# A change to a kernel

A Trainium2 kernel in raw Bass for eight cores. Each change is traced through the code before it is run; then its result is given, and at the end why.

## The reference

~~~python
import jax, jax.numpy as jnp
from jax import lax
D_MODEL = 4096
BATCH = 4
SEQ = 4096
DEPTH = 1
D_MIX = D_MODEL
W_A = D_MIX // 2
W_B = D_MIX - W_A
CONV_A = 3
CONV_B = 31
D_IN = 4 * W_A + 3 * W_B
SPLITS = (W_A, 2 * W_A, 3 * W_A, 4 * W_A, 4 * W_A + W_B, 4 * W_A + 2 * W_B)
EPS = 1e-6
def _rmsnorm(x, g):
    xf = x.astype(jnp.float32)
    y = xf * lax.rsqrt(jnp.mean(xf * xf, axis=-1, keepdims=True) + EPS)
    return (y * g.astype(jnp.float32)).astype(x.dtype)
def _layernorm(x, g, b):
    xf = x.astype(jnp.float32)
    mu = jnp.mean(xf, axis=-1, keepdims=True)
    xc = xf - mu
    var = jnp.mean(xc * xc, axis=-1, keepdims=True)
    y = xc * lax.rsqrt(var + EPS) * g.astype(jnp.float32) + b.astype(jnp.float32)
    return y.astype(x.dtype)
def _causal_depthwise_conv(u, w):
    k, ch = w.shape
    return lax.conv_general_dilated(
        u, w[:, None, :].astype(u.dtype),
        window_strides=(1,), padding=((k - 1, 0),),
        dimension_numbers=("NWC", "WIO", "NWC"),
        feature_group_count=ch)
def setup_inputs(seed: int = 0) -> dict:
    key = jax.random.key(seed)
    ks = jax.random.split(key, 14)
    f32 = jnp.float32
    x = jax.random.normal(ks[0], (BATCH, SEQ, D_MODEL), f32)
    c = jax.random.normal(ks[1], (BATCH, D_MODEL), f32)
    norm_g = 1.0 + 0.01 * jax.random.normal(ks[2], (DEPTH, D_MODEL), f32)
    w_ada = 0.5 * D_MODEL ** -0.5 * jax.random.normal(ks[3], (DEPTH, D_MODEL, 3 * D_MODEL), f32)
    b_ada = 0.01 * jax.random.normal(ks[4], (DEPTH, 3 * D_MODEL), f32)
    w_in = D_MODEL ** -0.5 * jax.random.normal(ks[5], (DEPTH, D_MODEL, D_IN), f32)
    conv_a_w = CONV_A ** -0.5 * jax.random.normal(ks[6], (DEPTH, CONV_A, W_A), f32)
    conv_b_w = CONV_B ** -0.5 * jax.random.normal(ks[7], (DEPTH, CONV_B, W_B), f32)
    conv_b_b = 0.01 * jax.random.normal(ks[8], (DEPTH, W_B), f32)
    ln_b_g = 1.0 + 0.01 * jax.random.normal(ks[9], (DEPTH, W_B), f32)
    ln_b_b = 0.01 * jax.random.normal(ks[10], (DEPTH, W_B), f32)
    w_out = D_MIX ** -0.5 * jax.random.normal(ks[11], (DEPTH, D_MIX, D_MODEL), f32)
    final_g = 1.0 + 0.01 * jax.random.normal(ks[12], (D_MODEL,), f32)
    return {"x": x, "c": c, "norm_g": norm_g, "w_ada": w_ada, "b_ada": b_ada,
            "w_in": w_in, "conv_a_w": conv_a_w, "conv_b_w": conv_b_w,
            "conv_b_b": conv_b_b, "ln_b_g": ln_b_g, "ln_b_b": ln_b_b,
            "w_out": w_out, "final_g": final_g}
def reference(x, c, norm_g, w_ada, b_ada, w_in, conv_a_w, conv_b_w, conv_b_b,
              ln_b_g, ln_b_b, w_out, final_g):
    c_act = jax.nn.silu(c)
    for l in range(DEPTH):
        mod = c_act @ w_ada[l] + b_ada[l]
        shift, scale, gate = jnp.split(mod, 3, axis=-1)
        h = _rmsnorm(x, norm_g[l]) * (1.0 + scale[:, None, :]) + shift[:, None, :]
        proj = jnp.einsum("bsd,de->bse", h, w_in[l])
        a_b, a_c, a_x, a_z, b_v, b_g, b_z = jnp.split(proj, SPLITS, axis=-1)
        y_a = a_b * _causal_depthwise_conv(a_c * a_x, conv_a_w[l]) * jax.nn.silu(a_z)
        u = b_v * jax.nn.sigmoid(b_g)
        u = _causal_depthwise_conv(u, conv_b_w[l]) + conv_b_b[l]
        y_b = jax.nn.silu(_layernorm(u, ln_b_g[l], ln_b_b[l])) * jax.nn.silu(b_z)
        y = jnp.concatenate([y_a, y_b], axis=-1)
        x = x + gate[:, None, :] * jnp.einsum("bse,ed->bsd", y, w_out[l])
    return _rmsnorm(x, final_g)
~~~

## The kernel

This version passes the check below. Parts that the changes do not touch are left out, as marked.

~~~python
from contextlib import ExitStack
import itertools
import numpy as np
import concourse.bass as bass
import concourse.mybir as mybir
from concourse.bass_utils import run_bass_kernel_spmd
F32 = mybir.dt.float32
BF16 = mybir.dt.bfloat16
ALU = mybir.AluOpType
AF = mybir.ActivationFunctionType
AX = mybir.AxisListType
EPS = 1e-6
CONV_A = 3
CONV_B = 31
HALO = 32
TAPS = 12
TH = 1024
T = 512
STEPS = 7
EARLY = 8
ROWS_AT = 12
W_EARLY = 4
SEGS = ("ab", "ac", "ax", "az", "bv", "bg", "bz")
def build_program(D, NTOK):
    KC = D // 128
    WA = D // 2
    CA = WA // 128
    NH = NTOK // TH
    NG = NTOK // T
    SEG = {sg: i * CA for i, sg in enumerate(SEGS)}
    NW = 3
    NADA = 3
    NSH = 4
    ACH = D // 2
    nc = bass.Bass("TRN2", target_bir_lowering=False, dynamic_dma_scratch_size=8192)
    def din(name, shape):
        return nc.dram_tensor(name, shape, F32, kind="ExternalInput").ap()
# ... lines 38 to 54 left out
    outT = nc.dram_tensor("outT", [KC, 128, NTOK], F32, kind="ExternalOutput").ap()
    zd = nc.dram_tensor("zd", [NH, CA, 128, TH], F32).ap()
    azd = nc.dram_tensor("azd", [NH, CA, 128, TH], F32).ap()
    vd = nc.dram_tensor("vd", [NH, CA, 128, TH], F32).ap()
    yd = nc.dram_tensor("yd", [KC, 128, NTOK], BF16).ap()
    woc = nc.dram_tensor("woc", [KC, 128, KC * 128], BF16).ap()
    loads, units, smalls = [], [], []
    last_unit, last_small, small_in = {}, {}, {}
    def load(what, c):
        loads.append((what, c))
        return len(loads) - 1
    def unit(ld, hf):
        units.append((loads[ld][0], loads[ld][1], hf, ld))
        last_unit[ld] = len(units) - 1
    def small(ld):
        smalls.append((loads[ld][0], loads[ld][1], ld))
        last_small[ld] = len(smalls) - 1
        small_in[len(units) - 1] = len(smalls) - 1
# ... lines 73 to 88 left out
    U_LAST = len(units)
    LN_UNIT = {1: (0, 0), 2: (0, 1)}
# ... lines 91 to 98 left out
    NU = len(units)
    NL = len(loads)
    NO = NG * KC
# ... lines 102 to 108 left out
    def conv_steps(n):
        return CONV_B + 3 if n % 2 == 0 else CONV_B
    ends = list(itertools.accumulate(conv_steps(n) for n in range(2 * CA)))
    plan, before, done = [], [], 0
# ... lines 113 to 126 left out
    with ExitStack() as st:
        def sb(name, shape, dt=F32):
            return st.enter_context(nc.sbuf_tensor(name, shape, dt))
        def sem(name):
            return st.enter_context(nc.semaphore(name))
        hx = sb("hx", [128, KC, TH])
        h16 = hx[:].bitcast(BF16)
        ws = [sb("ws%d" % i, [128, KC, 128], BF16) for i in range(NW)]
        ar = sb("ar", [128, 13384])
# ... lines 136 to 184 left out
        pr = [st.enter_context(nc.psum_tensor("pr%d" % i, [128, TH], F32)) for i in range(3)]
        pm = st.enter_context(nc.psum_tensor("pm", [128, TH], F32))
        def swc(sg, c):
            i = SEGS.index(sg)
            return sw[:, i, c:c + 1]
        def pms(k):
            return pm[:, (k % 2) * T:(k % 2) * T + HALO]
# ... lines 192 to 206 left out
        d_xr = [sem("d_xr%d" % i) for i in range(4)]
        d_out = [sem("d_out%d" % i) for i in range(KC)]
        p_u, p_h, p_o, p_rs, p_ss = (sem(n) for n in ("p_u", "p_h", "p_o", "p_rs", "p_ss"))
        a_c, a_hsq, a_sq0, a_rs = (sem(n) for n in ("a_c", "a_hsq", "a_sq0", "a_rs"))
# ... lines 211 to 218 left out
        v_s2, v_t2, v_ln, v_n, v_yb = (sem(n) for n in ("v_s2", "v_t2", "v_ln", "v_n", "v_yb"))
        v_ox, v_ss, v_so, v_fin = (sem(n) for n in ("v_ox", "v_ss", "v_so", "v_fin"))
        NCONST = 10
        def evac(u):
            sg, c, hf, ld = units[u]
            n = 2 * c + hf + 1
            if sg == "ln":
                return (a_mean, hf + 1) if c == 0 else (v_ln, 3 * hf + 1)
            return {"bg": (a_bt, n), "bv": (v_bv, n), "ac": (a_ac, n), "ax": (v_ax, n), "ab": (v_ab, n),
                    "bz": (a_raw, raw_no.get((sg, c, hf), 0) + 1),
                    "az": (a_raw, raw_no.get((sg, c, hf), 0) + 1)}[sg]
        def small_evac(k):
            sg, c, ld = smalls[k]
            return {"bg": (a_htb, 2 * c + 1), "bv": (v_hbv, 2 * c + 2), "ac": (a_hta, c + 1), "ax": (v_hax, 2 * c + 2),
                    "ab": (v_hab, c + 1), "az": (a_hz, c + 1), "bz": (a_hz, CA + c + 1),
                    "ga0": (a_hga, 2 * c + 1), "ga1": (a_hga, 2 * c + 2)}[sg]
# ... lines 235 to 238 left out
        def program_pe(e):
            def mean_rows(k, src, w):
                if k > 0:
                    e.wait_ge(v_rs, 2 * k - 1)
                for t in range(0, w, T):
                    n = min(T, w - t)
                    ins = e.matmul(pm[:, t:t + n], lhsT=ones[:], rhs=src[:, t:t + n], start=True, stop=True)
                ins.then_inc(p_rs, 1)
            def ln_sums(u):
                sg, which, hf, ld = units[u]
                e.wait_ge(*evac(u - 3))
                if hf == 0:
                    e.wait_ge(v_s2, 2 * CA)
                    src = (s1, s2)[which]
                else:
                    e.wait_ge(v_t2, 2 * CA)
                    src = (t1, t2)[which]
                for t in (0, T):
                    ins = e.matmul(pr[u % 3][:, t:t + T], lhsT=ones[:], rhs=src[:, t:t + T], start=True, stop=True)
                ins.then_inc(p_u, 1)
# ... lines 259 to 289 left out
            def row_sums(g):
                e.wait_ge(v_ss, (KC - 1) * (g + 1))
                e.wait_ge(*small_evac(len(smalls) - 1))
                e.wait_ge(*small_evac(len(smalls) - 2))
                if g >= 2:
                    e.wait_ge(v_so, 2 * (g - 2) + 1)
                e.matmul(pm[:, (g % 2) * T:(g % 2 + 1) * T], lhsT=ones[:], rhs=ss[g % 2], start=True,
                         stop=True).then_inc(p_ss, 1)
# ... lines 298 to 304 left out
            for kc in range(KC):
                e.wait_ge(v_h0, kc + 1)
                for s in range(3):
                    for t in (0, T):
                        ins = e.matmul(pr[s][:, t:t + T], lhsT=ws[s][:, kc, :], rhs=h16[:, kc, t:t + T],
                                       start=(kc == 0), stop=(kc == KC - 1))
                    if kc == KC - 1:
                        ins.then_inc(p_u, 1)
            for u in range(3, NU):
                if units[u][0] == "ln":
                    ln_sums(u)
                else:
                    product(u)
                if u == ROWS_AT:
                    e.wait_ge(v_x1, KC)
                    mean_rows(2, rs, TH)
            for o in range(NO):
                g, d = divmod(o, KC)
                if o < 6:
                    e.wait_ge(*evac(NU - 3 + o // 2))
                else:
                    e.wait_ge(v_ox, o - 5)
                i = NL + o
                e.wait_ge(d_w[i % NW], 16 * (i // NW + 1))
                b = 2 * ((NU + o // 2) % 3) + o % 2
                if o == 0:
                    e.wait_ge(d_ya, 64)
                elif d == 0 and g >= 2:
                    e.wait_ge(d_y[g % 2], 64)
                for kc in range(KC):
                    if o == 0 and kc >= CA:
                        e.wait_ge(v_yb, kc - CA + 1)
                    ins = e.matmul(pr[b // 2][:, (b % 2) * T:(b % 2 + 1) * T], lhsT=ws[i % NW][:, kc, :],
                                   rhs=h16[:, kc, (g % 2) * T:(g % 2 + 1) * T], start=(kc == 0), stop=(kc == KC - 1))
                ins.then_inc(p_o, 1)
                if d == 0 and g > 0:
                    row_sums(g - 1)
            row_sums(NG - 1)
        def program_act(e):
            def rsq(k, dst):
                e.wait_ge(v_rs, 2 * k + 1)
                e.activation(out=dst, in_=dst, func=AF.Sqrt).then_inc(a_rs, 1)
            def store_raw(r):
                sg, c, hf = raws[r]
                e.wait_ge(a_raw, r + 1)
                src = (zst3 if r >= RAW_P3 else zst)[r % 2]
                e.dma_start(out=(zd if sg == "bz" else azd)[hf, c], in_=src).then_inc(d_zs[r % 2], 16)
            def raw(r):
                u = unit_no[raws[r]]
                e.wait_ge(p_u, u + 1)
                if r >= 2:
                    e.wait_ge(d_zs[r % 2], 16 * (r // 2))
                else:
                    e.wait_ge(v_dot, 2 * KC)
                if r in (RAW_P3, RAW_P3 + 1):
                    e.wait_ge(v_conv, NH * CA)
                e.activation(out=(zst3 if r >= RAW_P3 else zst)[r % 2], in_=pr[u % 3][:], func=AF.Copy).then_inc(a_raw, 1)
                if r not in (0, RAW_P3):
                    store_raw(r - 1)
            def shift_part(sg, c, scale=1.0):
                k = small_no[(sg, c)]
                e.wait_ge(p_h, k + 1)
                return e.activation(out=swc(sg, c), in_=pms(k)[:, 1:2], func=AF.Copy, scale=scale)
            def gate_column(half, c):
                k = small_no[("ga%d" % half, c)]
                d = 2 * c + half
                e.wait_ge(p_h, k + 1)
                e.activation(out=mod[:, 2 * KC + d:2 * KC + d + 1], in_=pms(k)[:, 1:2], func=AF.Identity,
                             bias=bada_s[:, 2 * KC + d:2 * KC + d + 1]).then_inc(a_hga, 1)
            def ln_mean(hf):
                u = unit_no[("ln", 0, hf)]
                e.wait_ge(p_u, u + 1)
                if hf == 0:
                    e.wait_ge(v_s2, 2 * CA)
                else:
                    e.wait_ge(v_ln, 3)
                e.activation(out=mean, in_=pr[u % 3][:], func=AF.Copy, scale=1.0 / WA).then_inc(a_mean, 1)
            def ln_root(hf):
                e.wait_ge(v_ln, 3 * hf + 2)
                e.activation(out=lnr, in_=lnr, func=AF.Sqrt).then_inc(a_ln, 1)
            def ln_silu(hf, c):
                n = hf * CA + c
                m = CA + n
                e.wait_ge(d_zl[n % 2], 16 * (n // 2 + 1))
                e.wait_ge(a_hz, CA + c + 1)
                e.activation(out=act_r[n % 2], in_=act_r[n % 2], func=AF.Silu, bias=swc("bz", c)).then_inc(a_z, 1)
                e.wait_ge(v_n, n + 1)
                e.activation(out=vb[m % 2], in_=vb[m % 2], func=AF.Silu, scale=lng[:, c:c + 1],
                             bias=lnb[:, c:c + 1]).then_inc(a_s, 1)
            e.wait_ge(d_c, 16)
            e.activation(out=cbc, in_=cbc, func=AF.Silu).then_inc(a_c, 1)
            e.wait_ge(d_xh, 16)
            e.activation(out=sqh, in_=xh[:], func=AF.Square).then_inc(a_hsq, 1)
            for kc in range(KC):
                e.wait_ge(d_x0[kc // 2], 16)
                if kc == 0:
                    dst = rs
                else:
                    if kc >= 3:
                        e.wait_ge(v_acc, kc - 2)
                    if kc == 1:
                        e.wait_ge(v_hred, 1)
                    dst = xb[kc % 2]
                e.activation(out=dst, in_=hx[:, kc, :], func=AF.Square).then_inc(a_sq0, 1)
            e.wait_ge(d_const, 16 * NCONST)
            e.activation(out=cact[:], in_=c_s[:], func=AF.Silu).then_inc(a_c, 1)
            rsq(0, rsh[:])
            rsq(1, rs)
            for r in range(RAW_P3):
                raw(r)
                if unit_no[raws[r]] == ROWS_AT:
                    rsq(2, rs)
            store_raw(RAW_P3 - 1)
            for c in range(CA):
                shift_part("bg", c, 0.5).then_inc(a_sw, 1)
                e.wait_ge(a_sw, c + 1)
                k = small_no[("bg", c)]
                if c > 0:
                    e.wait_ge(v_hbv, 2 * c)
                e.activation(out=htb[:], in_=pms(k), func=AF.Tanh, scale=0.5, bias=swc("bg", c)).then_inc(a_htb, 1)
                e.wait_ge(a_htb, 2 * c + 1)
                e.activation(out=htb[:], in_=htb[:], func=AF.Identity, bias=ones[:, 0:1]).then_inc(a_htb, 1)
                for hf in range(NH):
                    n = 2 * c + hf
                    u = unit_no[("bg", c, hf)]
                    e.wait_ge(p_u, u + 1)
                    if n >= 2:
                        e.wait_ge(v_ya, n - 1)
                    else:
                        e.wait_ge(v_sdot, 4 * KC)
                    e.activation(out=act_r[hf], in_=pr[u % 3][:], func=AF.Tanh, scale=0.5,
                                 bias=swc("bg", c)).then_inc(a_bt, 1)
                    e.wait_ge(a_bt, n + 1)
                    e.activation(out=act_r[hf], in_=act_r[hf], func=AF.Identity, bias=ones[:, 0:1]).then_inc(a_bg, 1)
                gate_column(0, c)
                gate_column(1, c)
                shift_part("ac", c).then_inc(a_sac, 1)
                e.wait_ge(a_sac, c + 1)
                k = small_no[("ac", c)]
                if c > 0:
                    e.wait_ge(v_hax, 2 * c)
                e.activation(out=hta[:], in_=pms(k), func=AF.Identity, bias=swc("ac", c)).then_inc(a_hta, 1)
                for hf in range(NH):
                    n = 2 * c + hf
                    u = unit_no[("ac", c, hf)]
                    e.wait_ge(p_u, u + 1)
                    e.wait_ge(v_bv, n + 1)
                    e.activation(out=act_r[hf], in_=pr[u % 3][:], func=AF.Identity, bias=swc("ac", c)).then_inc(a_ac, 1)
                shift_part("az", c).then_inc(a_hz, 1)
                e.wait_ge(a_hz, c + 1)
                for hf in range(NH):
                    e.wait_ge(d_az[hf], 16 * (c + 1))
                    e.activation(out=act_r[hf], in_=act_r[hf], func=AF.Silu, bias=swc("az", c)).then_inc(a_az, 1)
            for c in range(CA):
                shift_part("bz", c).then_inc(a_hz, 1)
                raw(RAW_P3 + c)
                if c == 1:
                    ln_mean(0)
                if c == 2:
                    ln_root(0)
                for j in fin_at.get(c, ()):
                    ln_silu(0, j)
            store_raw(len(raws) - 1)
            ln_mean(1)
            ln_root(1)
            def row_root(g):
                e.wait_ge(v_so, 2 * g + 1)
                e.activation(out=rstdo, in_=rstdo, func=AF.Sqrt).then_inc(a_so, 1)
            for o in range(NO):
                g, d = divmod(o, KC)
                if d == 0 and g > 0:
                    row_root(g - 1)
                e.wait_ge(v_ox, o + 1)
                if d == 0:
                    if g >= 2:
                        e.wait_ge(p_ss, g - 1)
                    else:
                        e.wait_ge(v_t2, 2 * CA)
                    dst = ss[g % 2]
                else:
                    k = g * (KC - 1) + d - 1
                    if k >= 2:
                        e.wait_ge(v_ss, k - 1)
                    else:
                        e.wait_ge(p_u, NU)
                    dst = osq[k % 2]
                e.activation(out=dst, in_=hx[:, d, T:2 * T], func=AF.Square).then_inc(a_osq, 1)
                if o in fin_out:
                    ln_silu(1, fin_out[o])
            row_root(NG - 1)
        def program_dve(e):
            own = [0]
            def step(ins):
                own[0] += 1
                ins.then_inc(v_s, 1)
            def after():
                e.wait_ge(v_s, own[0])
            def rstd(k, dst, src):
                e.wait_ge(p_rs, k + 1)
                e.tensor_scalar(out=dst, in0=src, scalar1=1.0 / D, scalar2=EPS, op0=ALU.mult,
                                op1=ALU.add).then_inc(v_rs, 1)
                e.wait_ge(a_rs, k + 1)
                e.reciprocal(out=dst, in_=dst).then_inc(v_rs, 1)
            def conv():
                for n in range(2 * CA):
                    c, hf = divmod(n, 2)
                    u, v = ub[hf], vb[hf]
                    wt = [wB[:, c * CONV_B + k:c * CONV_B + k + 1] for k in range(CONV_B)]
                    e.wait_ge(v_bv, n + 1)
                    if n >= 2:
                        e.wait_ge(d_vs[hf], 16 * c)
                    else:
                        e.wait_ge(d_zs[hf], 16 * (RAW_P3 // 2))
                    after()
                    step(e.tensor_scalar(out=v, in0=u[:, 0:TH], scalar1=wt[0], scalar2=bB[:, c:c + 1], op0=ALU.mult,
                                         op1=ALU.add))
                    yield
                    for k in range(1, CONV_B):
                        after()
                        ins = e.scalar_tensor_tensor(out=v, in0=u[:, k:k + TH], scalar=wt[k], in1=v, op0=ALU.mult,
                                                     op1=ALU.add)
                        if k == CONV_B - 1:
                            ins.then_inc(v_conv, 1)
                        else:
                            step(ins)
                        yield
                    if hf == 1:
                        continue
                    e.wait_ge(v_conv, n + 1)
                    if c == 0:
                        e.tensor_copy(out=s1, in_=v).then_inc(v_s2, 1)
                        yield
                        e.tensor_tensor(out=s2, in0=v, in1=v, op=ALU.mult).then_inc(v_s2, 1)
                        yield
                    else:
                        e.wait_ge(v_s2, 2 * c)
                        e.tensor_tensor(out=s1, in0=s1, in1=v, op=ALU.add).then_inc(v_s2, 1)
                        yield
                        step(e.tensor_tensor(out=vsq, in0=v, in1=v, op=ALU.mult))
                        yield
                        after()
                        e.tensor_tensor(out=s2, in0=s2, in1=vsq, op=ALU.add).then_inc(v_s2, 1)
                    yield
            gen = conv()
            place = [0]
            def taps():
                for _ in range(plan[place[0]]):
                    next(gen, None)
                place[0] += 1
            def ln_add(c):
                v = vb[c % 2]
                e.wait_ge(d_vl[c % 2], 16 * (c // 2 + 1))
                if c == 0:
                    e.wait_ge(v_ya, NH * CA)
                    e.tensor_copy(out=t1, in_=v).then_inc(v_t2, 1)
                    e.tensor_tensor(out=t2, in0=v, in1=v, op=ALU.mult).then_inc(v_t2, 1)
                else:
                    e.wait_ge(v_t2, 2 * c)
                    step(e.tensor_tensor(out=tsq, in0=v, in1=v, op=ALU.mult))
                    e.tensor_tensor(out=t1, in0=t1, in1=v, op=ALU.add).then_inc(v_t2, 1)
                    after()
                    e.tensor_tensor(out=t2, in0=t2, in1=tsq, op=ALU.add).then_inc(v_t2, 1)
            def ln_final(hf):
                u = unit_no[("ln", 1, hf)]
                e.wait_ge(a_mean, hf + 1)
                e.wait_ge(p_u, u + 1)
                if hf == 1:
                    e.wait_ge(v_yb, CA)
                step(e.tensor_tensor(out=lnm, in0=mean, in1=mean, op=ALU.mult))
                after()
                e.scalar_tensor_tensor(out=lnr, in0=pr[u % 3][:], scalar=1.0 / WA, in1=lnm, op0=ALU.mult,
                                       op1=ALU.subtract).then_inc(v_ln, 1)
                e.wait_ge(v_ln, 3 * hf + 1)
                e.tensor_scalar(out=lnr, in0=lnr, scalar1=EPS, scalar2=None, op0=ALU.add).then_inc(v_ln, 1)
                e.wait_ge(a_ln, hf + 1)
                step(e.reciprocal(out=lnr, in_=lnr))
                after()
                e.scalar_tensor_tensor(out=lnm, in0=mean, scalar=-1.0, in1=lnr, op0=ALU.mult,
                                       op1=ALU.mult).then_inc(v_ln, 1)
            def ln_norm(hf, c):
                n = hf * CA + c
                m = CA + n
                v = vb[m % 2]
                e.wait_ge(d_vl[m % 2], 16 * (m // 2 + 1))
                e.wait_ge(v_ln, 3 * hf + 3)
                step(e.tensor_tensor(out=v, in0=v, in1=lnr, op=ALU.mult))
                after()
                e.tensor_tensor(out=v, in0=v, in1=lnm, op=ALU.add).then_inc(v_n, 1)
            def ln_out(hf, c):
                n = hf * CA + c
                m = CA + n
                e.wait_ge(a_s, n + 1)
                e.wait_ge(a_z, n + 1)
                if hf == 0:
                    dst = h16[:, CA + c, 0:TH]
                    e.wait_ge(p_u, U_LAST)
                else:
                    dst = ybf[c % 2]
                    e.wait_ge(d_ys[c % 2], 16 * (CA + c // 2))
                e.tensor_tensor(out=dst, in0=vb[m % 2], in1=act_r[n % 2], op=ALU.mult).then_inc(v_yb, 1)
            e.memset(ones[:], 1.0).then_inc(v_init, 1)
            e.wait_ge(d_const, 16 * NCONST)
            step(e.tensor_scalar(out=wB[:], in0=wB[:], scalar1=0.5, scalar2=None, op0=ALU.mult))
            e.wait_ge(a_hsq, 1)
            e.tensor_reduce(out=rsh[:], in_=sqh_tok, axis=AX.X, op=ALU.add).then_inc(v_hred, 1)
            e.wait_ge(a_sq0, 1)
            for kc in range(1, KC):
                e.wait_ge(a_sq0, kc + 1)
                if kc > 1:
                    e.wait_ge(v_acc, kc - 1)
                e.tensor_tensor(out=rs, in0=rs, in1=xb[kc % 2], op=ALU.add).then_inc(v_acc, 1)
            rstd(0, rsh[:], pm[:, 0:HALO])
            rstd(1, rs, pm[:])
            e.wait_ge(v_rs, 4)
            e.wait_ge(a_c, 1)
            kc = 0
            m = 0
            for gi, gn in enumerate(groups):
                for j in range(kc, kc + gn):
                    for part in range(2):
                        e.wait_ge(d_ada[m % NADA], 16 * (m // NADA + 1))
                        e.scalar_tensor_tensor(out=adab[m % NADA], in0=adab[m % NADA], scalar=1.0,
                                               in1=cbc[:, part * ACH:(part + 1) * ACH], op0=ALU.mult, op1=ALU.mult,
                                               accum_out=acs[:, part, j:j + 1]).then_inc(v_dot, 1)
                        m += 1
                e.wait_ge(v_dot, m)
                cols = slice(KC + kc, KC + kc + gn)
                step(e.tensor_tensor(out=mod[:, cols], in0=acs[:, 0, kc:kc + gn], in1=acs[:, 1, kc:kc + gn], op=ALU.add))
                after()
                e.tensor_tensor(out=mod[:, cols], in0=mod[:, cols], in1=bada_s[:, cols], op=ALU.add).then_inc(v_mod, 1)
                e.wait_ge(v_mod, 2 * gi + 1)
                e.scalar_tensor_tensor(out=gs[:, kc:kc + gn], in0=mod[:, cols], scalar=1.0, in1=ngp[:, kc:kc + gn],
                                       op0=ALU.add, op1=ALU.mult).then_inc(v_mod, 1)
                e.wait_ge(v_mod, 2 * gi + 2)
                for j in range(kc, kc + gn):
                    e.scalar_tensor_tensor(out=h16[:, j, 0:TH], in0=hx[:, j, :], scalar=gs[:, j:j + 1], in1=rs,
                                           op0=ALU.mult, op1=ALU.mult).then_inc(v_h0, 1)
                    e.scalar_tensor_tensor(out=hh[:, j, 0:HALO], in0=xh[:, j, :], scalar=gs[:, j:j + 1], in1=rsh[:],
                                           op0=ALU.mult, op1=ALU.mult).then_inc(v_hh, 1)
                kc += gn
            def shift_dot(m):
                j, part = divmod(m, 4)
                e.wait_ge(d_sh[m % NSH], 16 * (m // NSH + 1))
                e.scalar_tensor_tensor(out=shb[m % NSH], in0=shb[m % NSH], scalar=1.0,
                                       in1=cbc[:, part * TH:(part + 1) * TH], op0=ALU.mult, op1=ALU.mult,
                                       accum_out=ach[:, part, j:j + 1]).then_inc(v_sdot, 1)
            for j in range(KC):
                e.wait_ge(d_x[j % 2], 16 * (j // 2 + 1))
                if j == 0:
                    e.wait_ge(v_h0, KC)
                    e.tensor_tensor(out=rs, in0=xb[0], in1=xb[0], op=ALU.mult).then_inc(v_x1, 1)
                else:
                    step(e.tensor_tensor(out=xb[j % 2], in0=xb[j % 2], in1=xb[j % 2], op=ALU.mult))
                    after()
                    e.wait_ge(v_x1, j)
                    e.tensor_tensor(out=rs, in0=rs, in1=xb[j % 2], op=ALU.add).then_inc(v_x1, 1)
            e.wait_ge(v_x1, KC)
            m = 0
            while m < EARLY:
                shift_dot(m)
                m += 1
            rstd(2, rs, pm[:])
            e.wait_ge(v_rs, 6)
            for j in range(KC):
                e.wait_ge(d_x[j % 2], 16 * (KC // 2 + j // 2 + 1))
                e.scalar_tensor_tensor(out=h16[:, j, TH:2 * TH], in0=xb[j % 2], scalar=gs[:, j:j + 1], in1=rs,
                                       op0=ALU.mult, op1=ALU.mult).then_inc(v_h1, 1)
            while m < 4 * KC:
                shift_dot(m)
                m += 1
# ... lines 675 to 780 left out
            def row_rstd(g):
                e.wait_ge(p_ss, g + 1)
                if g == 0:
                    e.wait_ge(p_u, NU)
                e.tensor_scalar(out=rstdo, in0=pm[:, (g % 2) * T:(g % 2 + 1) * T], scalar1=1.0 / D, scalar2=EPS,
                                op0=ALU.mult, op1=ALU.add).then_inc(v_so, 1)
                e.wait_ge(a_so, g + 1)
                e.reciprocal(out=rstdo, in_=rstdo).then_inc(v_so, 1)
                e.wait_ge(v_so, 2 * g + 2)
            def final(g, d):
                e.scalar_tensor_tensor(out=hx[:, d, T:2 * T], in0=hx[:, d, T:2 * T], scalar=fgp[:, d:d + 1], in1=rstdo,
                                       op0=ALU.mult, op1=ALU.mult).then_inc(v_fin, 1)
            def square_sum(g, d):
                if d == 0:
                    return
                k = g * (KC - 1) + d - 1
                e.wait_ge(a_osq, g * KC + d + 1)
                if d > 1:
                    e.wait_ge(v_ss, k)
                e.tensor_tensor(out=ss[g % 2], in0=ss[g % 2], in1=osq[k % 2], op=ALU.add).then_inc(v_ss, 1)
            e.wait_ge(a_hga, 2 * CA)
            for g in range(NG):
# ... lines 803 to 808 left out
                for d in range(KC):
                    o = g * KC + d
                    b = 2 * ((NU + o // 2) % 3) + o % 2
                    e.wait_ge(p_o, o + 1)
                    e.wait_ge(d_xr[o % 4], 16 * (o // 4 + 1))
                    if g > 0:
                        e.wait_ge(d_out[d], 16 * g)
                    e.scalar_tensor_tensor(out=hx[:, d, T:2 * T], in0=pr[b // 2][:, (b % 2) * T:(b % 2 + 1) * T],
                                           scalar=mod[:, 2 * KC + d:2 * KC + d + 1], in1=xres[o % 4], op0=ALU.mult,
                                           op1=ALU.add).then_inc(v_ox, 1)
                    if d > 0:
                        square_sum(g, d - 1)
                    if o in fin_out:
                        j = fin_out[o]
                        ln_norm(1, j)
                        if j > 0:
                            ln_out(1, j - 1)
                    if o == max(fin_out) + 2:
                        ln_out(1, CA - 1)
                    if g > 0:
                        for _ in range(2):
                            if done < KC:
                                final(g - 1, done)
                                done += 1
                square_sum(g, KC - 1)
            row_rstd(NG - 1)
            for d in range(KC):
                final(NG - 1, d)
        def program_pool(e):
            for i in range(NL + NO):
                b = i % NW
                if i == 0:
                    e.wait_ge(v_dot, W_EARLY)
                if i >= NW:
                    old = i - NW
                    if old >= NL:
                        e.wait_ge(p_o, old - NL + 1)
                    elif old in last_unit:
                        e.wait_ge(p_u, last_unit[old] + 1)
                    else:
                        e.wait_ge(p_h, last_small[old] + 1)
                if i < NL:
                    sg, c = loads[i]
                    if sg in ("ga0", "ga1"):
                        src = wgate[2 * c + (sg == "ga1")]
                    else:
                        src = win[SEG[sg] + c]
                    e.dma_start(out=ws[b][:], in_=src.rearrange("p (k m) -> p k m", k=KC)).then_inc(d_w[b], 16)
                    if sg in ("bv", "ab"):
                        d = 2 * c + (sg == "ab")
                        e.dma_start(out=woc[d], in_=wout[d]).then_inc(d_woc, 16)
                else:
                    if i == NL:
                        e.wait_ge(d_woc, 16 * KC)
                    d = (i - NL) % KC
                    e.dma_start(out=ws[b][:], in_=woc[d].rearrange("p (k m) -> p k m", k=KC)).then_inc(d_w[b], 16)
        def program_sp(e):
            def load_sum(c):
                if c >= 2:
                    e.wait_ge(v_t2, 2 * (c - 1))
                else:
                    e.wait_ge(d_vs[c], 16 * CA)
                    e.wait_ge(v_s2, 2 * CA)
                e.dma_start(out=vb[c % 2], in_=vd[1, c]).then_inc(d_vl[c % 2], 16)
            def load_norm(hf, c):
                n = hf * CA + c
                m = CA + n
                if n >= 2:
                    e.wait_ge(v_yb, n - 1)
                else:
                    e.wait_ge(v_t2, 2 * (CA - 1 + c))
                    e.wait_ge(v_ya, NH * CA)
                e.dma_start(out=vb[m % 2], in_=vd[hf, c]).then_inc(d_vl[m % 2], 16)
                if hf == 1:
                    for i in range(2):
                        e.wait_ge(d_zs[i], 16 * (len(raws) // 2))
                e.dma_start(out=act_r[n % 2], in_=zd[hf, c]).then_inc(d_zl[n % 2], 16)
            def store_y(what, c, hf):
                if what == "A":
                    e.wait_ge(v_ya, 2 * c + hf + 1)
                    row, b = c, hf
                else:
                    e.wait_ge(v_yb, hf * CA + c + 1)
                    row, b = CA + c, c % 2
                e.dma_start(out=yd[row, :, hf * TH:(hf + 1) * TH], in_=ybf[b]).then_inc(d_ys[b], 16)
            stored_v = [0]
            def store_v_until(steps):
                while stored_v[0] < 2 * CA and ends[stored_v[0]] <= steps:
                    c, hf = divmod(stored_v[0], 2)
                    e.wait_ge(v_conv, stored_v[0] + 1)
                    e.dma_start(out=vd[hf, c], in_=vb[hf]).then_inc(d_vs[hf], 16)
                    stored_v[0] += 1
            def load_y(g):
                for q in range(4):
                    k = KC // 4
                    e.dma_start(out=h16[:, q * k:(q + 1) * k, (g % 2) * T:(g % 2 + 1) * T],
                                in_=yd[q * k:(q + 1) * k, :, g * T:(g + 1) * T].rearrange("k p t -> p k t")
                                ).then_inc(d_y[g % 2], 16)
            e.dma_start(out=cbc, in_=c_bc).then_inc(d_c, 16)
            for dst, src in ((bada_s, bada), (ngp, ngp_d), (fgp, fgp_d), (wA, wA_d), (wB, wB_d), (bB, bB_d),
                             (lng, lng_d), (lnb, lnb_d), (hm, hm_d), (c_s, c_pp)):
                e.dma_start(out=dst[:], in_=src).then_inc(d_const, 16)
            e.dma_start(out=xh[:], in_=xTh).then_inc(d_xh, 16)
            for q in range(KC // 2):
                e.dma_start(out=hx[:, 2 * q:2 * q + 2, :],
                            in_=xT[2 * q:2 * q + 2, :, 0:TH].rearrange("k p t -> p k t")).then_inc(d_x0[q], 16)
            m = 0
            for j in range(KC):
                for part in range(2):
                    if m >= NADA:
                        e.wait_ge(v_dot, m - NADA + 1)
                    e.dma_start(out=adab[m % NADA],
                                in_=wada[KC + j, :, part * ACH:(part + 1) * ACH]).then_inc(d_ada[m % NADA], 16)
                    m += 1
            def load_x1(again, j):
                if again:
                    if j < 2:
                        e.wait_ge(v_x1, KC - 1 + j)
                    else:
                        e.wait_ge(v_h1, j - 1)
                else:
                    if j < 2:
                        e.wait_ge(v_acc, KC - 1)
                    else:
                        e.wait_ge(v_x1, j - 1)
                e.dma_start(out=xb[j % 2], in_=xT[j, :, TH:2 * TH]).then_inc(d_x[j % 2], 16)
            def load_shift(m):
                j, part = divmod(m, 4)
                if m >= NSH:
                    e.wait_ge(v_sdot, m - NSH + 1)
                else:
                    e.wait_ge(v_dot, 2 * KC)
                e.dma_start(out=shb[m % NSH], in_=wada[j, :, part * TH:(part + 1) * TH]).then_inc(d_sh[m % NSH], 16)
            for j in range(KC):
                load_x1(False, j)
            for m in range(EARLY):
                load_shift(m)
            for j in range(KC):
                load_x1(True, j)
            for m in range(EARLY, 4 * KC):
                load_shift(m)
            for c in range(CA):
                store_v_until(before[10 * c])
                store_v_until(before[10 * c + 3])
                for hf in range(NH):
                    e.wait_ge(v_ax, 2 * c + hf + 1)
                    r = raw_no[("az", c, hf)]
                    e.wait_ge(d_zs[r % 2], 16 * (r // 2 + 1))
                    e.dma_start(out=act_r[hf], in_=azd[hf, c]).then_inc(d_az[hf], 16)
                    store_v_until(before[10 * c + 6 + hf])
                for hf in range(NH):
                    store_y("A", c, hf)
            store_v_until(ends[-1])
            for i in range(2):
                e.wait_ge(d_ys[i], 16 * CA)
            e.wait_ge(p_u, U_LAST)
            for q in range(4):
                k = CA // 4
                e.dma_start(out=h16[:, q * k:(q + 1) * k, 0:TH],
                            in_=yd[q * k:(q + 1) * k, :, 0:TH].rearrange("k p t -> p k t")).then_inc(d_ya, 16)
            for c in range(CA):
                for j in sum_at.get(c, ()):
                    load_sum(j)
                for j in fin_at.get(c, ()):
                    load_norm(0, j)
            def store_out(q):
                g, d = divmod(q, KC)
                e.wait_ge(v_fin, q + 1)
                e.dma_start(out=outT[d, :, g * T:(g + 1) * T], in_=hx[:, d, T:2 * T]).then_inc(d_out[d], 16)
            stored = 0
            for o in range(NO):
                g, d = divmod(o, KC)
                if o >= 4:
                    e.wait_ge(v_ox, o - 3)
                else:
                    for i in range(2):
                        e.wait_ge(d_zs[i], 16 * (len(raws) // 2))
                e.dma_start(out=xres[o % 4], in_=xT[d, :, g * T:(g + 1) * T]).then_inc(d_xr[o % 4], 16)
                if o - 1 in fin_out:
                    j = fin_out[o - 1]
                    load_norm(1, j)
                    if j >= 2:
                        store_y("B", j - 2, 1)
                if o == max(fin_out) + 5:
                    store_y("B", CA - 2, 1)
                    store_y("B", CA - 1, 1)
                if d == 12 and g in (1, 2):
                    e.wait_ge(p_o, g * KC)
                    for i in range(2):
                        e.wait_ge(d_ys[i], 16 * (CA + CA // 2))
                    load_y(g + 1)
                if g > 0:
                    for _ in range(8 if d == 0 else 2):
                        if stored < g * KC:
                            store_out(stored)
                            stored += 1
            while stored < NO:
                store_out(stored)
                stored += 1
            for d in range(KC):
                e.wait_ge(d_out[d], 16 * NG)
        with nc.Block() as block:
            block.tensor(program_pe)
            block.scalar(program_act)
            block.vector(program_dve)
            block.gpsimd(program_pool)
            block.sync(program_sp)
    return nc
def make_in_maps(x, c, norm_g, w_ada, b_ada, w_in, conv_a_w, conv_b_w, conv_b_b, ln_b_g, ln_b_b, w_out,
                 final_g, n_cores):
    B, SEQ, D = x.shape
    per_b = n_cores // B
    NTOK = SEQ // per_b
    KC = D // 128
    WA = D // 2
    CA = WA // 128
    f32 = np.float32
    def pp(v, n):
        return np.ascontiguousarray(np.asarray(v, f32).reshape(n, 128).T)
    def tiles(w, n):
        return np.ascontiguousarray(np.asarray(w, f32).reshape(KC, 128, n, 128).transpose(2, 1, 0, 3)
                                    .reshape(n, 128, KC * 128))
    w_ada0 = np.asarray(w_ada[0], f32)
    shared = {
        "wadaT": np.ascontiguousarray(w_ada0[:, :2 * D].T).reshape(2 * KC, 128, D),
        "wgate_r": tiles(w_ada0[:, 2 * D:], KC),
        "bada_pp": pp(b_ada[0], 3 * KC),
        "win_r": tiles(w_in[0], 7 * CA),
        "wout_r": tiles(w_out[0], KC),
        "ng_pp": pp(norm_g[0], KC),
        "fg_pp": pp(final_g, KC),
        "wA_pp": np.ascontiguousarray(np.asarray(conv_a_w[0], f32).reshape(CONV_A, CA, 128).transpose(2, 1, 0)
                                      .reshape(128, CA * CONV_A)),
        "wB_pp": np.ascontiguousarray(np.asarray(conv_b_w[0], f32).reshape(CONV_B, CA, 128).transpose(2, 1, 0)
                                      .reshape(128, CA * CONV_B)),
        "bB_pp": pp(conv_b_b[0], CA), "lng_pp": pp(ln_b_g[0], CA), "lnb_pp": pp(ln_b_b[0], CA),
    }
    in_maps = []
    for core in range(n_cores):
        b, half = divmod(core, per_b)
        s0 = half * NTOK
        xs = np.asarray(x[b, s0:s0 + NTOK, :], f32)
        if s0 >= HALO:
            xh = np.asarray(x[b, s0 - HALO:s0, :], f32)
            mask = 1.0
        else:
            xh = np.zeros((HALO, D), f32)
            mask = 0.0
        m = dict(shared)
        m["xT"] = np.ascontiguousarray(xs.T).reshape(KC, 128, NTOK)
        m["xTh"] = np.ascontiguousarray(xh.T.reshape(KC, 128, HALO).transpose(1, 0, 2))
        m["c_bc"] = np.ascontiguousarray(np.broadcast_to(np.asarray(c[b], f32)[None, :], (128, D)))
        m["c_pp"] = pp(c[b], KC)
        m["hmask"] = np.full((128, 1), mask, f32)
        in_maps.append(m)
    return in_maps, NTOK
_CACHE = {}
def kernel(x, c, norm_g, w_ada, b_ada, w_in, conv_a_w, conv_b_w, conv_b_b, ln_b_g, ln_b_b, w_out, final_g,
           n_cores=8):
    x = np.asarray(x)
    B, SEQ, D = x.shape
    in_maps, NTOK = make_in_maps(x, np.asarray(c), np.asarray(norm_g), np.asarray(w_ada), np.asarray(b_ada),
                                 np.asarray(w_in), np.asarray(conv_a_w), np.asarray(conv_b_w),
                                 np.asarray(conv_b_b), np.asarray(ln_b_g), np.asarray(ln_b_b),
                                 np.asarray(w_out), np.asarray(final_g), n_cores)
    key = (D, NTOK)
    if key not in _CACHE:
        _CACHE[key] = build_program(D, NTOK)
    nc = _CACHE[key]
    res = run_bass_kernel_spmd(nc, in_maps, core_ids=list(range(n_cores)))
    per_b = n_cores // B
    out = np.empty((B, SEQ, D), np.float32)
    for core in range(n_cores):
        b, half = divmod(core, per_b)
        out[b, half * NTOK:(half + 1) * NTOK, :] = res.results[core]["outT"].reshape(D, NTOK).T
    return out
~~~

## The check

Each version is built for the chip and then run in the instruction-level simulator with its race detector on. The run must end, and the outputs must be finite and agree with the reference within bounds. A version can fail by a data race, a semaphore race, a deadlock, NaN or inf, wrong values, a read of memory that it has not written, or a refusal by the build. The simulator fills memory that was never written with NaN and refuses most reads of bytes that still belong to an earlier tile.

## Change 1, to the kernel above

~~~diff
--- before.py
+++ after.py
@@ -467,9 +467,14 @@
             store_raw(len(raws) - 1)
             ln_mean(1)
             ln_root(1)
+            def store_out(q):
+                g, d = divmod(q, KC)
+                e.wait_ge(v_fin, q + 1)
+                e.dma_start(out=outT[d, :, g * T:(g + 1) * T], in_=hx[:, d, T:2 * T]).then_inc(d_out[d], 16)
             def row_root(g):
                 e.wait_ge(v_so, 2 * g + 1)
                 e.activation(out=rstdo, in_=rstdo, func=AF.Sqrt).then_inc(a_so, 1)
+            stored = 0
             for o in range(NO):
                 g, d = divmod(o, KC)
                 if d == 0 and g > 0:
@@ -491,7 +496,15 @@
                 e.activation(out=dst, in_=hx[:, d, T:2 * T], func=AF.Square).then_inc(a_osq, 1)
                 if o in fin_out:
                     ln_silu(1, fin_out[o])
+                if g > 0:
+                    for _ in range(6 if d == 0 else 2):
+                        if stored < g * KC - (0 if d == KC - 1 else 2):
+                            store_out(stored)
+                            stored += 1
             row_root(NG - 1)
+            while stored < NO:
+                store_out(stored)
+                stored += 1
         def program_dve(e):
             own = [0]
             def step(ins):
@@ -971,11 +984,6 @@
                     load_sum(j)
                 for j in fin_at.get(c, ()):
                     load_norm(0, j)
-            def store_out(q):
-                g, d = divmod(q, KC)
-                e.wait_ge(v_fin, q + 1)
-                e.dma_start(out=outT[d, :, g * T:(g + 1) * T], in_=hx[:, d, T:2 * T]).then_inc(d_out[d], 16)
-            stored = 0
             for o in range(NO):
                 g, d = divmod(o, KC)
                 if o >= 4:
@@ -997,14 +1005,6 @@
                     for i in range(2):
                         e.wait_ge(d_ys[i], 16 * (CA + CA // 2))
                     load_y(g + 1)
-                if g > 0:
-                    for _ in range(8 if d == 0 else 2):
-                        if stored < g * KC:
-                            store_out(stored)
-                            stored += 1
-            while stored < NO:
-                store_out(stored)
-                stored += 1
             for d in range(KC):
                 e.wait_ge(d_out[d], 16 * NG)
         with nc.Block() as block:
~~~

### Trace

1. Hunks, in order.
 - ACT, before `row_root`: defines `store_out(q)`, which waits on `v_fin`, starts a DMA from `hx[:, d, T:2 * T]` to `outT` and increments `d_out[d]`. It also sets `stored = 0`.
 - ACT loop over `o`: at the end of each trip with `g > 0`, up to 6 stores (`d == 0`) or 2, bounded by `g * KC`, or `g * KC - 2` where d is not KC - 1. After `row_root(NG - 1)`, the rest are drained.
 - SP: removes `store_out`, `stored`, the in-loop stores and the drain. The closing `d_out[d]` waits stay.
 - No buffer, bank or shape is new; the issuing queue and the place of the stores change.

2. Numbers. D = 4096 gives KC = 32. SEQ 4096 over two cores per batch gives NTOK = 2048, so NG = 4 and NO = 128. The semaphores at stake are `v_fin`, `d_out[0..31]`, `v_ox` and `a_osq`.

3. Is the moved DMA legal on ACT? Source is SBUF float32 and destination is DRAM float32, with no cast. ACT already starts DMAs in `store_raw`. The Trainium skill's DMA page gives SP and ACT both as hardware-descriptor issuers of plain copies. The names `outT`, `hx`, `d_out` and `v_fin` are in the enclosing scope. This closes. `d_out[d]` gets one increment of 16 per g, still from one issuer.

4. Is the data ready when read? `e.wait_ge(v_fin, q + 1)` stands directly before the DMA, and `final` increments `v_fin` in order of q. The read of the finished column is ordered; the write over it in the next g is held by `e.wait_ge(d_out[d], 16 * g)` in DVE. Data order is kept, so the question becomes whether these waits can all be met.

5. ACT's trips for g = 0, o = 0..31: `if g > 0` is false and no store is issued, so `stored` is 0 and every `d_out` is 0. Each trip waits `e.wait_ge(v_ox, o + 1)` and squares the column. DVE for g = 0 skips its `d_out` wait. The last such trip, o = 31, needs v_ox ≥ 32, which DVE gives with its trip o = 31. This part has no new wait.

6. ACT's trip o = 32 (g = 1, d = 0). In order:
 - `row_root(0)` waits v_so ≥ 1, which `row_rstd(0)` gives after the row sum.
 - `e.wait_ge(v_ox, o + 1)` asks for v_ox ≥ 33.
 - the Square into `ss[1]`, with `a_osq`.
 - only then the new `if g > 0` block, whose first call is `store_out(0)`; the bound is 32 - 2 = 30, so it is allowed.
 So `store_out(0)` is behind v_ox ≥ 33 on ACT's own program.

7. Who gives the 33rd `v_ox`? Only the DVE line ending `.then_inc(v_ox, 1)` in trip o = 32. In front of it stand, in program order, `e.wait_ge(p_o, o + 1)`, `e.wait_ge(d_xr[o % 4], ...)` and, since g = 1, `e.wait_ge(d_out[d], 16 * g)`, which is d_out[0] ≥ 16.
 - Can d_out[0] reach 16 any other way? Its printed increment is in `store_out` alone, and q = 0 is the only q with d = 0, g = 0. Before trip 32, step 5 shows none issued.
 - DVE waits for `store_out(0)`; ACT issues `store_out(0)` after v_ox ≥ 33; v_ox ≥ 33 needs DVE past that wait. The cycle is closed, on every schedule.

8. Does some earlier path open it? The DVE lines before the d loop for g are left out, but they run on DVE and the SP store that used to serve d_out[0] is deleted. In the code before the change, SP's trip o = 32 waited v_ox ≥ 29 and then called `store_out(0)`, needing v_fin ≥ 1; that store did not need v_ox 33. Thus the old place had the slack, and the new place has none.

9. Remaining places. The reduced bound (30, then 32 at d = 31) defers the last two stores of a row group to d = 31. There d_out[31] ≥ 16 is needed by DVE's o = 63, while ACT's o = 63 stores q = 30 and 31 only after v_ox ≥ 64. DVE's o = 62 likewise needs d_out[30], which ACT stores no earlier than its o = 63 trip. The same cycle would appear there, but trip 32 is met first. SP would stall at its `xres` loads and final `d_out` waits as a consequence. PE stops too, once its `v_ox` waits run out.

10. Forecast: no race or illegal operand was found; steps 6 and 7 give a two-engine cycle at the first column of g = 1, between ACT's `e.wait_ge(v_ox, 33)` and DVE's `e.wait_ge(d_out[0], 16)`. It depends on no timing. The run should stop there without producing the output.

Verdict before the run: it deadlocks (chance of passing: 2 in 100).

### Result

The version deadlocked.

~~~text
DeadlockException: Deadlock detected!
simulate(): machine quiescent with 5 timeline(s) still parked — deadlock:
  Core 0: DVE waits for ACT, ACT waits for DVE.
  Core 0: DVE is stuck at I-30915 (EventSemaphore, just before kernel.py:829): d_out0 (Sem151) is 0 and must be >= 16. ACT I-25560 (DMACopy, kernel.py:473) would add 16, but comes 4 instructions after I-25556, where ACT is stuck; 3 more instructions would add to it.
  Core 0: ACT is stuck at I-25556 (EventSemaphore, just before kernel.py:496): v_ox (Sem235) is 32 and must be >= 33. DVE I-30916 (TensorScalarPtr, kernel.py:829) would add 1, but comes 1 instruction after I-30915, where DVE is stuck; 95 more instructions would add to it.
  Core 0: PE is stuck at I-21128 (EventSemaphore, just before kernel.py:337): v_ox (Sem235) is 32 and must be >= 33. DVE I-30916 (TensorScalarPtr, kernel.py:829) would add 1, but comes 1 instruction after I-30915, where DVE is stuck; 95 more instructions would add to it.
  Core 0: SP is stuck at I-33393 (EventSemaphore, just before kernel.py:994): v_ox (Sem235) is 32 and must be >= 33. DVE I-30916 (TensorScalarPtr, kernel.py:829) would add 1, but comes 1 instruction after I-30915, where DVE is stuck; 95 more instructions would add to it.
  Core 0: PL is stuck at I-32181 (EventSemaphore, just before kernel.py:877): p_o (Sem185) is 38 and must be >= 39. PE I-21161 (Matmult, kernel.py:337) would add 1, but comes 33 instructions after I-21128, where PE is stuck; 89 more instructions would add to it.
~~~

## Trying a fix

Steps 6 and 7 found it: ACT at I-25556 wants v_ox 33 before `store_out(0)`; DVE at I-30915 wants that store's d_out0 16. The stores must precede ACT's `v_ox` wait, after `row_root`. Step 9's reduced bound must go too, or `d_out[30]` closes the cycle again.

~~~diff
--- before.py
+++ after.py
@@ -480,4 +480,9 @@
                 if d == 0 and g > 0:
                     row_root(g - 1)
+                if g > 0:
+                    for _ in range(6 if d == 0 else 2):
+                        if stored < g * KC:
+                            store_out(stored)
+                            stored += 1
                 e.wait_ge(v_ox, o + 1)
                 if d == 0:
@@ -497,9 +502,4 @@
                 if o in fin_out:
                     ln_silu(1, fin_out[o])
-                if g > 0:
-                    for _ in range(6 if d == 0 else 2):
-                        if stored < g * KC - (0 if d == KC - 1 else 2):
-                            store_out(stored)
-                            stored += 1
             row_root(NG - 1)
             while stored < NO:
~~~

Before its `v_ox` wait in trip d, ACT now has issued min(32, 6 + 2d) stores of the previous group, which covers `d_out[d]`. The new risk is a `v_fin` count not yet due. DVE likely makes six `final` calls in left-out lines: before the change, SP's eight stores preceded the `xres` load for DVE's next trip, and trip 32 prints only two. Two more per trip then match. Column order stays guarded, so a pass is likely. Chance of passing: 92 in 100.

The patched version passed the check.

The patched version passed, not run on a chip. The run shows that the stores, `v_fin` counts included, no longer close a cycle. It cures the fault: all stores stay on ACT. It gives up the change's `- 2` and puts the in-loop stores' `v_fin` waits before ACT's Square. For trip 32 one store ahead of the wait would do. The hunks ran together, so neither is proven alone. The six `final` calls are a guess at left-out lines.

## Why change 1 failed

The rule, from the code and the message, is that an engine's program cannot issue a later instruction past its own unmet wait.

In the passing kernel SP held the stores. In its trip o = 32 the `v_ox` wait before `store_out(0)` asked for 29, which DVE gives before it needs that store.

A chip would hang too (not run): the Trainium skill's page on hangs lists an unsatisfiable set of semaphore waits as a cause.

The trace in hindsight. The forecast was right. Step 7, with the counts of steps 5 and 6, decided it. Step 9 is right that SP stalls at its `xres` loads, but its words "and final `d_out` waits" are false. SP stops at the `xres` load of o = 36 and never reaches the final waits. The second fault in step 9 recounts correctly: q = 0 to 29 would be issued by o = 44, then q = 30 waits for ACT's o = 63, while DVE's o = 62 needs `d_out[30]`. No run reached it; the patched version lacks it, since its bound is `g * KC`. Step 8 set aside the left-out DVE lines, and the result confirms that they do not break the cycle.

To carry over. When DMA stores move from one engine's program to another, list the waits the new engine meets before each store, and check that none needs an instruction that stands, directly or through other engines, behind a wait for that same store's increment. Do it at the first store and again where a bound defers the last ones.
